# A change to a kernel

A Trainium2 kernel in raw Bass. Each change is traced through the code before it is run; then its result is given, and at the end why.

## The inputs

From the reference program:

~~~python
D_MODEL = 1024
BATCH = 1
SEQ = 512
DEPTH = 2
N_A = (DEPTH + 1) // 2
N_B = DEPTH - N_A
GLA_HEADS = 4
QK_DIM = D_MODEL // 2
V_DIM = D_MODEL
DK = QK_DIM // GLA_HEADS
DV = V_DIM // GLA_HEADS
GATE_RANK = 16
GATE_NORMALIZER = 16.0
CHUNK = 64
A_IN_DIM = 2 * QK_DIM + V_DIM + GATE_RANK + V_DIM
SB_HEADS = 16
SB_HEAD_DIM = D_MODEL // SB_HEADS
SB_DIM = SB_HEADS * SB_HEAD_DIM
Q_BLOCK = 128
N_GROUPS = 4
EXPERTS_PER_GROUP = 4
N_EXPERTS = N_GROUPS * EXPERTS_PER_GROUP
TOP_K = 2
D_EXPERT = D_MODEL // 2
RMS_EPS = 1e-6
kernel_name = "yoco_gla_stickbreaking_hmoe"
_drawn_inputs = setup_inputs
def setup_inputs(seed: int = 0) -> dict:
    key = jax.random.key(seed)
    ks = iter(jax.random.split(key, 32))
    f32 = jnp.float32
    def nrm(shape, scale):
        return jax.random.normal(next(ks), shape, f32) * scale
    def gain(shape):
        return 1.0 + 0.01 * jax.random.normal(next(ks), shape, f32)
    D = D_MODEL
    return {
        "x": jax.random.normal(next(ks), (BATCH, SEQ, D), f32),
        "a_norm": gain((N_A, D)),
        "a_w_in": nrm((N_A, D, A_IN_DIM), D ** -0.5),
        "a_w_gk2": nrm((N_A, GATE_RANK, QK_DIM), GATE_RANK ** -0.5),
        "a_b_gk2": nrm((N_A, QK_DIM), 0.01),
        "a_o_norm": gain((N_A, DV)),
        "a_w_out": nrm((N_A, V_DIM, D), V_DIM ** -0.5),
        "kv_norm": gain((D,)),
        "w_kv": nrm((D, 2 * SB_DIM), D ** -0.5),
        "b_norm": gain((N_B, D)),
        "b_w_q": nrm((N_B, D, SB_DIM), D ** -0.5),
        "b_w_out": nrm((N_B, SB_DIM, D), SB_DIM ** -0.5),
        "m_norm": gain((DEPTH, D)),
        "m_w_group": nrm((DEPTH, D, N_GROUPS), D ** -0.5),
        "m_b_group": nrm((DEPTH, N_GROUPS), 0.01),
        "m_w_expert": nrm((DEPTH, D, N_EXPERTS), D ** -0.5),
        "m_b_expert": nrm((DEPTH, N_EXPERTS), 0.01),
        "m_w_gate": nrm((DEPTH, N_EXPERTS, D, D_EXPERT), D ** -0.5),
        "m_w_up": nrm((DEPTH, N_EXPERTS, D, D_EXPERT), D ** -0.5),
        "m_w_down": nrm((DEPTH, N_EXPERTS, D_EXPERT, D), D_EXPERT ** -0.5),
        "final_norm": gain((D,)),
    }
def setup_inputs(seed=0):
    import zlib
    import numpy as np
    out = dict(_drawn_inputs(seed))
    spreads = {}
    factors = {'a_b_gk2': 3.748,
     'kv_norm': 4.57,
     'b_norm': 7.94,
     'm_b_group': 2.79,
     'm_b_expert': 3.998,
     'final_norm': 5.898}
    for name, (base, spread) in spreads.items():
        noise = np.random.default_rng([zlib.crc32(name.encode()), seed]).standard_normal(out[name].shape)
        drawn = base * np.exp(spread * noise) if base else spread * noise
        out[name] = __import__('jax').numpy.asarray(drawn.astype(out[name].dtype))
    for name, factor in factors.items():
        out[name] = (out[name] * factor).astype(out[name].dtype)
    return out
~~~

## The kernel

This version passes the check below. Parts that the changes do not touch are left out, as marked.

~~~python
from contextlib import ExitStack
import concourse.bass as bass
import numpy as np
from concourse import mybir
F32 = mybir.dt.float32
F32R = mybir.dt.float32r
BF16 = mybir.dt.bfloat16
I32 = mybir.dt.int32
U32 = mybir.dt.uint32
ALU = mybir.AluOpType
ACT = mybir.ActivationFunctionType
AX = mybir.AxisListType
P = 128
D = 1024
T = 512
NT = T // P
KT = D // P
EPS = 1e-6
LAYERS = 2
GH, DK, DV, RANK, CHUNK = 4, 128, 256, 16, 64
# ... lines 21 to 25 left out
SH, SD = 16, 64
PAIRS = SH // 2
# ... lines 28 to 30 left out
ZC = 5 * T // 2
NG, EG = 4, 4
NE = NG * EG
F = 512
# ... lines 35 to 40 stand in the diff
XG = 4
STEPS = 4
# ... lines 43 to 50 stand in the diff
SMALL = 4
class Chain:
    def __init__(self, eng, sem):
        self.eng, self.sem, self.n = eng, sem, 0
    def __call__(self, *instructions):
        for ins in instructions:
# ... lines 57 to 59 left out
def trunk(nc, x, a_norm, a_w_in, a_w_gk2, a_b_gk2, a_o_norm, a_w_out, kv_norm, w_kv, b_norm, b_w_q,
          b_w_out, m_norm, m_w_group, m_b_group, m_w_expert, m_b_expert, m_w_gate, m_w_up, m_w_down,
          final_norm, out):
    with ExitStack() as ctx:
        def sb(name, shape, dt=F32):
            return ctx.enter_context(nc.sbuf_tensor(name, shape, dt))
        def sem(name):
            return ctx.enter_context(nc.semaphore(name))
        rows = nc.dram_tensor("normed_rows", [T, D], F32).ap()
        table = nc.dram_tensor("output_table", [ROWS, D], F32).ap()
        h = sb("h", [P, NT, D])
# ... lines 71 to 81 stand in the diff
        gain = sb("gain", [P, D])
        with nc.sbuf_tensor("pad_r", [P, 14336 + DV], F32R) as pad_r:
            pass
        with nc.sbuf_tensor("pad_b", [P, 2 * (14336 + DV)], BF16) as pad_b:
# ... lines 86 to 88 left out
        ident = sb("ident", [P, P])
        ident_b = sb("ident_b", [P, P], BF16)
        neg_mask = sb("neg_mask", [P, P], BF16)
        before = sb("before", [P, P], BF16)
# ... lines 93 to 109 left out
        gainT = sb("gainT", [P, 5 * KT])
# ... lines 111 to 121 stand in the diff
        qT = region(0, 2048).rearrange("p (h t) -> p h t", h=GH)
# ... lines 123 to 137 left out
        zt = [rawf[:, 5 * T:7 * T], rawf[:, 7 * T:8 * T], gain[:, :]]
# ... lines 139 to 144 stand in the diff
        over_raw = region(9728, BW)
        last_rows = pad[0:CAP, 11776:11776 + T]
        ht_over = [pad_r[:, 12288 + n * BK * CAP:12288 + (n + 1) * BK * CAP].rearrange("p (k c) -> p k c", k=BK) for n in (0, 1)]
# ... lines 148 to 155 stand in the diff
        free = [6144]
# ... lines 157 to 194 left out
        ps = ctx.enter_context(nc.psum_tensor("ps", [P, 8, 512], F32))
        psf = ps[:, :, :].rearrange("p b n -> p (b n)")
# ... lines 197 to 203 stand in the diff
                 "weights_done oT_hi_done hT_out router_loaded rows_stored")
        V = sems("lo_done dve_chain gains_out qk_out lr_ready ms_ready diag_ready xn_ready xT_lo_done h_half gates_in "
                 "gate_abs gate_cum q_dec k_inv gate_toend k_toend att_out state_done og_ready r_ready hT_half "
                 "group_diff second_diff sel_ready places_ready tokens_ready pos_ready last_list combined rstd_ready z_abs L_done L_lo_done oT_lo_done")
        M = sems("gains_tr bc_done blk_used xT_tr lr_done gates_done ktok_tr att_done upd_done inter_done out_half hT_tr logits_done "
# ... lines 209 to 250 stand in the diff
        a_cols = [2 * QK, 0, QK, 2 * QK + BN, G0, G0 + BN]
# ... lines 252 to 257 left out
        def expert_block(layer, kind, e, half):
            w = {"g": m_w_gate, "u": m_w_up, "d": m_w_down}[kind][layer]
            w = w[bass.ds(e, 1), :, :].rearrange("o k n -> (o k) n")
            if kind == "d":
                return w[half * 2 * P:(half + 1) * 2 * P, :].rearrange("(k p) n -> p k n", p=P)
            return w[half * BK * P:(half + 1) * BK * P, :].rearrange("(j p b) n -> p j (b n)", p=P, b=2)
# ... lines 264 to 270 stand in the diff
            return 2 * NT * layer + 2 * j + half + 1
# ... lines 272 to 279 left out
        PART_OF = [2, 0, 1, 0]
# ... lines 281 to 303 left out
        def over_loop(eng, layer, tile):
# ... lines 305 to 309 left out
            with eng.Else():
# ... lines 311 to 321 stand in the diff
                    load(streams[0][0], 0)
# ... lines 323 to 328 left out
            for layer in range(LAYERS):
                for n, src in enumerate(streams[layer]):
                    if layer == 0 and n < 2:
                        continue
                    if layer == 0 and n == A_BLOCKS - 2:
# ... lines 334 to 357 stand in the diff
                else:
                    sp.wait_ge(V["xn_ready"], NT * LAYERS + (1, 3, None, 4)[i])
                sp.dma_start(out[0, i * P:(i + 1) * P, :], xn[:, i, :]).then_inc(out_stored, 16)
# ... lines 361 to 370 stand in the diff
                    return
                for kk in range(BK):
                    n, cols = KT * gain_of(c) + BK * (c % 2) + kk, slice(BN * kk, BN * (kk + 1))
                    ins = se.activation(hi[:, cols], raw_block[:, cols], ACT.Copy, scale=gainT[:, n:n + 1])
                ins.then_inc(A["hi_done"], 1)
# ... lines 376 to 379 left out
            loads = [(gain_rows[KT * n:KT * (n + 1), :], g.rearrange("(k p) -> k p", p=P))
# ... lines 381 to 389 left out
            def rsqrt_first(first, last):
                norms[0] += 1
                act.wait_ge(V["ms_ready"], norms[0])
                se.activation(y1[:, first:last], ms[:, first:last], ACT.Ln).then_inc(A["act_chain"], 1)
# ... lines 394 to 400 stand in the diff
                                  accum_out=ss[:, n:n + 1]).then_inc(A["half_squared"], 1)
# ... lines 402 to 408 left out
                for j in range(NT - 1):
# ... lines 410 to 412 left out
                    act.wait_ge(V["xn_ready"], NT * layer + j + 1)
# ... lines 414 to 420 stand in the diff
                act.wait_ge(V["xn_ready"], NT * (layer + 1))
                act.wait_ge(V["rstd_ready"], layer + 1)
# ... lines 423 to 429 stand in the diff
                se.activation(ex, dd, ACT.Exp).then_inc(A["router_exp"], 1)
            def squares_of(event, i):
                wait_h(act, event, i)
                junk = {0: xn[:, i, :], 2: y_rows[2 * i], 4: region(4096 + D * i, D)}[event]
                se.activation(junk, h[:, i, :], ACT.Square, accum_out=ss[:, i:i + 1]).then_inc(A["ssq_done"], 1)
# ... lines 435 to 510 left out
            def x_hi(S, i):
                for f in (0, 1):
                    act.wait_ge(S["x_tr"], 2 * i + (f + 1))
                    se.copy(xg_hi[:, 4 * f:4 * f + 4, :],
                            ps[:, 4 + f, 0:4 * CAP].rearrange("p (k c) -> p k c", k=4)).then_inc(S["x_hi"], 1)
            def silu(S, i, reuse=True):
# ... lines 517 to 563 stand in the diff
                    e = act.value_load(over[0:1, bass.ds(j, 1)], min_val=0, max_val=NE - 1)
                    x_hi(S, j)
                    for b, (kind, half) in enumerate((k, f) for k in "gud" for f in (0, 1)):
                        if b:
                            act.wait_ge(W["lo"], 6 * j + b)
                        src = expert_block(layer, kind, e, half)
# ... lines 570 to 610 left out
            def weights(q, part):
                if part == 1 and q:
                    act.wait_ge(M["av_done"], q)
                act.wait_ge(M["sums_done"], 3 * q + (2, 1, 3)[part])
                se.activation(wt[:, ZPARTS[part]], z_of(q, part), ACT.Exp).then_inc(A["weights_done"], 1)
# ... lines 616 to 643 left out
            act.wait_ge(V["rstd_ready"], LAYERS + 2)
            act.wait_ge(V["xn_ready"], NT * LAYERS + 2)
            se.activation(xn[:, 2, :], xn[:, 2, :], ACT.Copy, scale=rstd[:, 2:3]).then_inc(A["xn_scaled"], 1)
# ... lines 647 to 654 stand in the diff
                    return
                for kk in range(BK):
                    n, cols = KT * gain_of(c) + BK * (c % 2) + kk, slice(BN * kk, BN * (kk + 1))
                    ins = ve.scalar_tensor_tensor(lo[:, cols], raw_block[:, cols], gainT[:, n:n + 1], hi[:, cols],
                                                  ALU.mult, ALU.subtract)
                ins.then_inc(V["lo_done"], 1)
# ... lines 661 to 706 left out
            def out_tiles(layer):
# ... lines 708 to 734 left out
# ... lines 735 to 741 stand in the diff
                ve.tensor_copy(hT[j % 2][:, BN:D], ps[:, 1, :]).then_inc(V["hT_half"], 1)
# ... lines 743 to 817 left out
            def gated(i):
                for j in range(GH):
                    o = xn[:, i, DV * j:DV * (j + 1)]
                    src = o if i < NT - 1 else o_of(i)[:, DV * j:DV * (j + 1)]
# ... lines 822 to 835 left out
            def x_lo(S, i):
                for f in (0, 1):
                    dve.wait_ge(S["x_hi"], 2 * i + (f + 1))
                    ve.tensor_tensor(xg_lo[:, 4 * f:4 * f + 4, :],
                                     ps[:, 4 + f, 0:4 * CAP].rearrange("p (k c) -> p k c", k=4),
                                     xg_hi[:, 4 * f:4 * f + 4, :], ALU.subtract).then_inc(S["x_lo"], 1)
            def mul(S, i, reuse=True):
                dve.wait_ge(S["silu"], i + 1)
# ... lines 844 to 888 stand in the diff
                    x_lo(S, j)
                    for b in range(6):
                        dve.wait_ge(W["hi"], 6 * j + (b + 1))
# ... lines 892 to 1045 left out
            def oT_lo(q):
                dve.wait_ge(A["oT_hi_done"], q + 1)
                ve.tensor_tensor(xT_lo[:, q, :], ps[:, 7, :], xT_hi[:, q, :], ALU.subtract).then_inc(V["oT_lo_done"], 1)
            def late_parts(q):
                z_abs(q, 1)
                z_abs(q, 2)
# ... lines 1052 to 1058 stand in the diff
            for q in range(PAIRS):
# ... lines 1060 to 1094 left out
        def _(pe):
# ... lines 1096 to 1113 left out
            def rstd_row_sums(event):
                pe.wait_ge(V["diag_ready"], NT * (event // 2 + 1))
                for i in range(NT):
                    ins = te.matmul(ps[:, 6, P * i:P * (i + 1)], neg_one[:, :].bitcast(F32), diag[:, i, :],
                                    start=i == 0, stop=True, skip_group_check=True)
# ... lines 1119 to 1125 stand in the diff
                    for kk in range(BK):
# ... lines 1127 to 1134 left out
                for j in range(NT):
# ... lines 1136 to 1143 left out
                        between_half()
# ... lines 1145 to 1151 stand in the diff
                            part = slice(P * j, P * (j + 1))
# ... lines 1153 to 1210 left out
            for i in range(NT):
# ... lines 1212 to 1231 left out
                for c in (2 * i, 2 * i + 1):
# ... lines 1233 to 1235 left out
                    rows = slice(CHUNK * (c % 2), CHUNK * (c % 2 + 1))
# ... lines 1237 to 1243 left out
            def out_proj(layer):
                c = L_BLOCKS * layer + 12
                def half(j, n, between=lambda: None):
                    if j >= 2:
                        pe.wait_ge(V["h_half"], h_halves(layer, j - 2, n))
# ... lines 1249 to 1255 stand in the diff
                            k, slot = BK * b + kk, split_slot(block)
# ... lines 1257 to 1283 left out
                last = NT - 1
# ... lines 1285 to 1298 left out
                logits(last, range(BK, KT))
# ... lines 1300 to 1310 stand in the diff
                    ins.then_inc(S["x_tr"], 1)
            def up_block(which, half, slot, used):
                for kk in range(BK):
                    k = BK * half + kk
                    wide = slice(BN * kk, BN * (kk + 1))
# ... lines 1316 to 1322 stand in the diff
                        wide = slice(D * kk + BN * n, D * kk + BN * (n + 1))
# ... lines 1324 to 1336 stand in the diff
                    ins = te.matmul(ps[0:CAP, bank, 0:2 * width], row_b[:, n, :], ids_b[:, n, :, 0:width],
                                    start=n == 0, stop=n == 2 * NT - 1)
                ins.then_inc(M["lists_done"], 1)
# ... lines 1340 to 1362 stand in the diff
                    for t in range(NT):
# ... lines 1364 to 1395 stand in the diff
                        if b == 4:
                            pe.wait_ge(S["h_lo"], j + 1)
                        if b < 4:
                            up_block(b // 2, b % 2, b % SPLIT, W["used"])
# ... lines 1400 to 1409 stand in the diff
                for i in tiles:
# ... lines 1411 to 1530 left out
        def _(pool):
# ... lines 1532 to 1578 left out
            def experts(layer):
                I = NE * layer
# ... lines 1581 to 1584 left out
                    ge.tensor_copy(token_now[:, slot:slot + 1], token[:, bass.ds(tile, 1)]).then_inc(S["column"], 1)
# ... lines 1586 to 1591 left out
                def store(S, row):
                    pool.dma_start(table[bass.ds(row, CAP), :], y_sb).then_inc(S["y_stored"], 16)
# ... lines 1594 to 1598 left out
                for i in range(1, NE):
# ... lines 1600 to 1608 stand in the diff
                    column_copy(S, j + NE, 0)
                    pool.wait_ge(S["column"], j + 1)
                    pool.sem_inc(S["column_seen"], 1)
                    gather(S, token_now[:, 0:1], 0)
                    pool.wait_ge(S["y_out"], j + 1)
                    pool.sem_inc(S["out_seen"], 1)
                    store(S, (j + NE) * CAP)
                    pool.wait_ge(S["y_stored"], 16 * j + 16)
                    pool.sem_inc(S["turn"], 1)
                pool.sem_inc(S["turn"], 1)
# ... lines 1619 to 1659 left out
~~~

## The check

Each version is built for the chip and then run in the instruction-level simulator with its race detector on. The run must end, and the outputs must be finite and agree with the reference within bounds. A version can fail by a data race, a semaphore race, a deadlock, NaN or inf, wrong values, a read of memory that it has not written, or a refusal by the build. The simulator fills memory that was never written with NaN and refuses most reads of bytes that still belong to an earlier tile. The race detector takes semaphore waits and drains, with what follows from them, as order. Queue order serves between TensorE's matmuls and transposes, except in the row-tile case below; on another engine it does not order a compute instruction's write after an earlier compute instruction's read, whatever the distance. It also counts as data races, when nothing orders them, two engines on one PSUM bank and 32-partition quadrant, reads included; two matmuls from different row tiles of one tiling mode into one bank and quadrant; and two Pool instructions in which different Q7 cores both read or both write the same 16 partitions, the cores being counted from each operand's start partition. A wait on an engine's compute instruction covers its earlier compute instructions. Most reads of SBUF or PSUM bytes last written under another tensor's name are refused, padding included.

## Change 1, to the kernel above

~~~diff
--- before.py
+++ after.py
@@ -35,6 +35,7 @@
 NR = NG + NE
 CAP = 96
 MAX_OVER = 10
+HALF, REST = 64, CAP - 64
 TILES = NE + MAX_OVER
 ROWS = TILES * CAP
 STEPS_OVER = (T - 1) // CAP
@@ -43,8 +44,8 @@
 BK = 4
 BN = 512
 BW = BK * BN
-RAW, RAW_E = 4, 6
-SPLIT, SPLIT_E = 2, 4
+RAW, PAIR_SLOTS = 4, 6
+SPLIT = 2
 A_BLOCKS = 16
 E_BLOCKS = 6
 L_BLOCKS = A_BLOCKS + NE * E_BLOCKS
@@ -71,11 +72,17 @@
         with nc.sbuf_tensor("xn_r", [P, NT * D], F32R) as xn_r:
             pass
         xn = sb("xn", [P, NT, D])
+        with nc.sbuf_tensor("xT_f", [P, 4, BW], F32) as xT_f:
+            pass
         xT_hi = sb("xT_hi", [P, KT, T], F32R)
         xT_lo = sb("xT_lo", [P, KT, T], F32R)
         raw = sb("raw", [P, RAW, BW])
+        with nc.sbuf_tensor("w_f", [P, 4, BW], F32) as w_f:
+            pass
         w_hi = sb("w_hi", [P, SPLIT, BW], F32R)
         w_lo = sb("w_lo", [P, SPLIT, BW], F32R)
+        with nc.sbuf_tensor("s_f", [P, 2 * ZC], F32) as s_f:
+            pass
         s_hi = sb("s_hi", [P, ZC], F32R)
         s_lo = sb("s_lo", [P, ZC], F32R)
         r_w = sb("r_w", [P, KT, NR])
@@ -111,11 +118,9 @@
         over = sb("over", [1, MAX_OVER + 1], I32)
         def region(start, width):
             return pad[:, start:start + width]
-        raw_slots = [raw[:, s, :] for s in range(RAW)] + [
-            xn[:, 2 * s:2 * s + 2, :].rearrange("p i n -> p (i n)") for s in range(RAW_E - RAW)]
-        hi_slots, lo_slots = ([w[:, s, :] for s in range(SPLIT)] + [
-            x_t[:, BK * s:BK * (s + 1), :].rearrange("p k t -> p (k t)") for s in range(SPLIT_E - SPLIT)]
-            for w, x_t in ((w_hi, xT_hi), (w_lo, xT_lo)))
+        raw_slots = [raw[:, s, :] for s in range(RAW)]
+        hi_slots, lo_slots = ([w[:, s, :] for s in range(SPLIT)] for w in (w_hi, w_lo))
+        pair_slots = [t[:, 2 * n:2 * n + 2, :] for t in (raw, w_f, xT_f) for n in range(2)]
         for layer in range(LAYERS):
             hi_slots.append(pad_r[:, 4096 * layer:4096 * layer + BW])
             lo_slots.append(pad_r[:, 4096 * layer + BW:4096 * layer + 2 * BW])
@@ -139,6 +144,10 @@
         L_hi = [pad_r[:, 12288:12288 + 4 * T], s_hi[:, 0:T], xn_r[:, 4 * T:6 * T]]
         L_lo = [xn_r[:, 0:4 * T], s_lo[:, 0:T], xn_r[:, 6 * T:8 * T]]
         xg = pad[0:CAP, 0:XG * D].rearrange("p (b n) -> p b n", b=XG)
+        sil2, hid2, y2 = region(4096, F - P), region(4608, F - P), region(8192, D - 2 * P)
+        xe = s_f[:, 0:KT * CAP].rearrange("p (k c) -> p k c", k=KT)
+        he = s_f[:, ZC + KT * CAP:ZC + (KT + BK) * CAP]
+        h_last = s_f[:, KT * CAP:(KT + BK) * CAP].rearrange("p (k c) -> p k c", k=BK)
         sil = pad[0:CAP, 4096:4096 + F]
         hid = pad[0:CAP, 4608:4608 + F]
         y_sb = pad[0:CAP, 8192:8192 + D]
@@ -148,8 +157,6 @@
         y_rows = [xn[:, i, :] for i in range(NT)] + [region(D * i, D) for i in range(NT)]
         rstd_row = region(12800, T)
         xg_hi, xg_lo = (t[:, 0:KT * CAP].rearrange("p (k c) -> p k c", k=KT) for t in (s_hi, s_lo))
-        ht_hi, ht_lo = (t[:, KT * CAP:(KT + BK) * CAP].rearrange("p (k c) -> p k c", k=BK)
-                        for t in (s_hi, s_lo))
         lr_hi, lr_lo = (t[:, 0:KT * RANK].rearrange("p (k c) -> p k c", k=KT) for t in (s_hi, s_lo))
         diag = region(13312 + P, NT * P).rearrange("p (i t) -> p i t", i=NT)
         gain_rows = pad[0:5 * KT, 13312:13312 + P]
@@ -197,7 +204,7 @@
         def sems(names):
             return {n: sem(n) for n in names.split()}
         x_loaded = [sem(f"x_loaded{i}") for i in range(NT)]
-        raw_loaded = [sem(f"raw_loaded{i}") for i in range(RAW_E)]
+        raw_loaded = [sem(f"raw_loaded{i}") for i in range(PAIR_SLOTS + RAW // 2)]
         out_stored = sem("out_stored")
         A = sems("gains_loaded small_loaded hi_done act_chain ssq_done rs_first xT_hi_done panel_out lr_hi_done bc_out "
                  "gate_ln gate_exp ktok_out half_squared o_squared xn_scaled router_exp z_exp z_ln "
@@ -209,42 +216,40 @@
                  "ranks_done lists_done last_tr last_done z_half za_done zb_done zg_done sums_done av_done")
         G = sems("consts pool_chain masked sg_ready L_hi_done La_lo_done gain_loaded zeroed over_ended")
         def expert_sems(tag, own):
-            names = f"x_loaded0 x_tr x_hi x_lo silu mul h_tr h_hi h_lo y_out y_stored {own}"
+            names = f"x_loaded0 x_tr silu mul h_tr y_out y_stored {own}"
             return {n: sem(f"{tag}_{n}") for n in names.split()}
-        E = expert_sems("first", "x_loaded1 x_loaded2 x_loaded3")
+        E = expert_sems("first", "x_loaded1 x_loaded2 x_loaded3 x_in h_in")
         GATHERS = NE // XG + 2
-        O = [expert_sems(f"over{l}", "turn out_seen column column_seen") for l in range(LAYERS)]
+        O = [expert_sems(f"over{l}", "turn out_seen column column_seen x_hi x_lo h_hi h_lo") for l in range(LAYERS)]
         OW = [{n: sem(f"over{l}_w_{n}") for n in "loaded hi lo used".split()}
               for l in range(LAYERS)]
         block = ctx.enter_context(nc.Block())
         ve, se, te, ge = nc.vector, nc.scalar, nc.tensor, nc.gpsimd
         def number(c, g=0):
             return STEPS * E_BLOCKS * g + c
-        def expert_part(c):
-            return c % L_BLOCKS - A_BLOCKS, c // L_BLOCKS
+        def splits(c):
+            return c + 1 - c // L_BLOCKS * NE * E_BLOCKS
         def raw_slot(c):
-            e = expert_part(c)[0]
-            return e % RAW_E if e >= 0 else (e + A_BLOCKS) % RAW
-        def raw_loads(c, g=0):
-            e, layer = expert_part(c)
-            both = (NE * E_BLOCKS // RAW_E, A_BLOCKS // RAW if raw_slot(c) < RAW else 0)
-            n = sum(both) * layer + (e // RAW_E + both[1] if e >= 0 else (e + A_BLOCKS) // RAW)
-            return 16 * (STEPS * E_BLOCKS // RAW_E * g + (n + 1))
+            return c % L_BLOCKS % RAW
+        def raw_of(c):
+            layer, n = divmod(c, L_BLOCKS)
+            i = (0, PAIR_SLOTS, 1, PAIR_SLOTS + 1)[n % RAW]
+            return raw_loaded[i], 16 * (n // RAW + 1) + (PAIR_LOADS + DENSE_LOADS if i < 2 else DENSE_LOADS) * layer
+        def pair_of(layer, p, g=0):
+            i = p % PAIR_SLOTS
+            before = PAIR_LOADS * layer + (DENSE_LOADS * (layer + 1) if i < 2 else 0)
+            return raw_loaded[i], before + 32 * (STEPS * E_BLOCKS // 2 // PAIR_SLOTS * g + (p // PAIR_SLOTS + 1))
         def split_slot(c):
-            e, layer = expert_part(c)
-            if e >= 0:
-                return (1, 0, 2, 3)[e % SPLIT_E]
-            n = e + A_BLOCKS
-            return n if n < 2 else SPLIT_E + layer if n in (2, 14) else SPLIT_E + 1 - layer if n == 15 else (n + 1) % 2
-        def last_before(c, slot):
-            return next((b for b in range(c - 1, -1, -1) if slot(b) == slot(c)), -1)
-        def raw_before(c):
-            return last_before(c, raw_slot)
-        def split_before(c):
-            return last_before(c, split_slot)
+            layer, n = divmod(c, L_BLOCKS)
+            return n if n < 2 else SPLIT + layer if n in (2, 14) else SPLIT + 1 - layer if n == 15 else (n + 1) % 2
+        def used_before_split(c):
+            layer, n = divmod(c, L_BLOCKS)
+            if n < 2 and layer:
+                return L_BLOCKS - 4
+            same = [L_BLOCKS * l + m for l in range(layer + 1) for m in range(A_BLOCKS) if L_BLOCKS * l + m < c]
+            return max((b + 1 for b in same if split_slot(b) == split_slot(c)), default=0)
         def gain_of(c):
-            e, layer = expert_part(c)
-            n = e + A_BLOCKS
+            layer, n = divmod(c, L_BLOCKS)
             return None if n >= 12 else 0 if layer == 0 else 2 if n < 8 else 3
         def panel(w, col, k0):
             return w[k0 * P:(k0 + BK) * P, col:col + BN].rearrange("(k p) n -> p k n", p=P)
@@ -264,7 +269,9 @@
         def blocks_of(layer):
             return layer * L_BLOCKS + A_BLOCKS
         LOOPS = (NE - 4) // STEPS
+        PAIR_LOADS, DENSE_LOADS = NE * E_BLOCKS // 2 // PAIR_SLOTS * 32, A_BLOCKS // RAW * 16
         LAST = 4 + E_BLOCKS * (NE - 2)
+        Y_STORES = 6
         def out_banks(j, half):
             return ps[:, 4 + 2 * (j % 2) + half, :]
         def h_halves(layer, j, half):
@@ -311,11 +318,28 @@
                 eng.nop()
         @block.sync
         def _(sp):
-            def load(src, c, g=0):
-                if raw_before(c) >= 0:
-                    sp.wait_ge(V["lo_done"], number(raw_before(c) + 1, g))
-                sp.dma_start(raw_slots[raw_slot(c)].rearrange("p (k n) -> p k n", n=src.shape[2]),
-                             src).then_inc(raw_loaded[raw_slot(c)], 16)
+            def load(src, c):
+                layer, n = divmod(c, L_BLOCKS)
+                if n >= RAW:
+                    sp.wait_ge(V["lo_done"], splits(c - RAW))
+                elif layer:
+                    sp.wait_ge(M["blk_used"], L_BLOCKS - 12 + 2 * (n // 2 + 1))
+                sp.dma_start(raw_slots[raw_slot(c)].rearrange("p (k n) -> p k n", n=src.shape[2]), src).then_inc(raw_of(c)[0], 16)
+            def load_pair(layer, p, blocks, g=0):
+                B = blocks_of(layer)
+                if p >= PAIR_SLOTS:
+                    sp.wait_ge(M["blk_used"], number(B + 2 * (p - PAIR_SLOTS) + 2, g))
+                elif p < 2:
+                    sp.wait_ge(V["lo_done"], splits(B - 3 + 2 * p))
+                else:
+                    sp.wait_ge(M["blk_used"], B - 2 if p < 4 else B)
+                for n, src in enumerate(blocks):
+                    sp.dma_start(pair_slots[p % PAIR_SLOTS][:, n, :].rearrange("p (k n) -> p k n", n=src.shape[2]),
+                                 src).then_inc(pair_of(layer, p)[0], 16)
+            def load_up(layer, p, e, half, g=0):
+                load_pair(layer, p, [expert_block(layer, kind, e, half) for kind in "gu"], g)
+            def load_down(layer, p, e, g=0):
+                load_pair(layer, p, [expert_block(layer, "d", e, half) for half in (0, 1)], g)
             for i in range(NT):
                 sp.dma_start(h[:, i, :], x[0, i * P:(i + 1) * P, :]).then_inc(x_loaded[i], 16)
                 if i == 0:
@@ -334,24 +358,24 @@
                         sp.wait_ge(V["og_ready"], NT)
                     load(src, layer * L_BLOCKS + n)
                 B = blocks_of(layer)
-                for n, (kind, half) in enumerate((k, f) for k in "gu" for f in (0, 1)):
-                    if layer and n == 0:
-                        sp.wait_ge(M["av_done"], PAIRS)
-                    load(expert_block(layer, kind, 0, half), B + n)
-                sp.wait_ge(A["rows_stored"], 16 * NT * (layer + 1))
+                if layer:
+                    sp.wait_ge(M["av_done"], PAIRS)
                 for half in (0, 1):
-                    load(expert_block(layer, "g", 1, half), B + 4 + half)
-                sp.wait_ge(E["x_loaded0"], 16 * (GATHERS * layer + 1))
-                def step(e, c, g=0, last=False):
-                    for n, (kind, d) in enumerate((("u", 0), ("d", -1), ("d", 0) if last else ("g", 1))):
-                        for half in (0, 1):
-                            load(expert_block(layer, kind, e + d, half), c + 2 * n + half, g)
+                    load_up(layer, half, 0, half)
+                def step(e, k, g=0):
+                    p = 3 * k - 1
+                    load_up(layer, p, e, 0, g)
+                    load_up(layer, p + 1, e, 1, g)
+                    if isinstance(e, int) and e == 1:
+                        sp.wait_ge(E["x_loaded0"], 16 * (GATHERS * layer + 1))
+                    load_down(layer, p + 2, e - 1, g)
                 for e in (1, 2):
-                    step(e, B + E_BLOCKS * e)
+                    step(e, e)
                 with sp.Fori(0, LOOPS) as g:
-                    for k in range(STEPS):
-                        step(STEPS * g + (k + 3), B + E_BLOCKS * (k + 3), g)
-                step(NE - 1, B + LAST + 2, last=True)
+                    for k in range(3, 3 + STEPS):
+                        step(STEPS * g + k, k, g)
+                step(NE - 1, NE - 1)
+                load_down(layer, 3 * NE - 1, NE - 1)
             for i in range(NT):
                 if i == 2:
                     sp.wait_ge(A["xn_scaled"], LAYERS + 1)
@@ -361,10 +385,10 @@
             sp.wait_ge(out_stored, 16 * NT)
         @block.scalar
         def _(act):
-            def split(c, g=0):
-                act.wait_ge(raw_loaded[raw_slot(c)], raw_loads(c, g))
-                if split_before(c) >= 0:
-                    act.wait_ge(M["blk_used"], number(split_before(c) + 1, g))
+            def split(c):
+                act.wait_ge(*raw_of(c))
+                if used_before_split(c):
+                    act.wait_ge(M["blk_used"], used_before_split(c))
                 hi, raw_block = hi_slots[split_slot(c)], raw_slots[raw_slot(c)]
                 if gain_of(c) is None:
                     se.copy(hi, raw_block).then_inc(A["hi_done"], 1)
@@ -394,7 +418,6 @@
                 act.wait_ge(A["act_chain"], norms[0])
                 se.activation(y0[:, first:last], y1[:, first:last], ACT.Exp, scale=-0.5).then_inc(A["rs_first"], 1)
             def out_tiles(layer):
-                B = blocks_of(layer)
                 def squares(j, first, last, n):
                     act.wait_ge(V["h_half"], h_halves(layer, j, last // BN - 1))
                     se.activation(xn[:, j, first:last], h[:, j, first:last], ACT.Square,
@@ -414,7 +437,6 @@
                     rows_out(j)
                 j = NT - 1
                 squares(j, 0, BN, j)
-                split(B)
                 hT_out(j, BN)
                 squares(j, BN, D, j + 1)
                 rsqrt_first(j, NT)
@@ -423,7 +445,6 @@
                 se.activation(xn[:, j, :], xn[:, j, :], ACT.Copy, scale=rstd[:, j:NT]).then_inc(A["xn_scaled"], 1)
                 act.wait_ge(A["xn_scaled"], layer + 1)
                 rows_out(j)
-                split(B + 1)
                 act.wait_ge(V["group_diff"], layer + 1)
                 se.activation(gd, gd, ACT.Exp).then_inc(A["router_exp"], 1)
                 act.wait_ge(V["second_diff"], layer + 1)
@@ -517,47 +538,35 @@
                 if reuse:
                     act.wait_ge(S["mul"], i)
                 se.activation(sil, ps[0:CAP, 0, :], ACT.Silu).then_inc(S["silu"], 1)
-            def h_hi(S, i, out=ht_hi):
+            def h_hi(S, i, out):
                 act.wait_ge(S["h_tr"], i + 1)
                 se.copy(out, ps[:, 6, 0:BK * CAP].rearrange("p (k c) -> p k c", k=BK)).then_inc(S["h_hi"], 1)
-            def y_out(S, i, stored=None):
+            def silu_of_parts(i, used, g=0, reuse=True):
+                act.wait_ge(M["blk_used"], number(used, g))
+                if reuse:
+                    act.wait_ge(E["mul"], i)
+                se.activation(sil2[:, 0:2 * P], ps[:, 0, 0:2 * P], ACT.Silu)
+                se.activation(sil2[:, 2 * P:3 * P], ps[:, 1, 0:P], ACT.Silu).then_inc(E["silu"], 1)
+            def y_out_of_parts(i, used, g=0, stored=None):
+                act.wait_ge(M["blk_used"], number(used, g))
                 if stored is not None:
-                    act.wait_ge(S["y_stored"], 16 * stored)
+                    act.wait_ge(E["y_stored"], 16 * Y_STORES * stored)
+                se.copy(y2, psf[:, 1024:1024 + D - 2 * P]).then_inc(E["y_out"], 1)
+            def y_out(S, i):
                 se.copy(y_sb, psf[0:CAP, 1024:2048]).then_inc(S["y_out"], 1)
             def experts(layer):
                 B, I = blocks_of(layer), NE * layer
                 se.preload_act_table_set("silu_and_others")
-                split(B + 2)
-                split(B + 3)
-                x_hi(E, I)
-                split(B + 4)
-                split(B + 5)
-                silu(E, I, layer > 0)
-                x_hi(E, I + 1)
-                split(B + 6)
-                split(B + 7)
-                def step(i, c, g, more, first=False):
-                    split(c + 4, g)
-                    split(c + 5, g)
-                    silu(E, i)
-                    if first:
-                        h_hi(E, i - 1)
-                    split(c + 6, g)
-                    split(c + 7, g)
-                    if more:
-                        x_hi(E, i + 1)
-                        split(c + 8, g)
-                        split(c + 9, g)
-                    else:
-                        act.wait_ge(M["blk_used"], number(c + 6, g))
-                    y_out(E, i - 1, None if isinstance(i, int) and i == 1 else i - 1 - layer)
-                    h_hi(E, i)
+                silu_of_parts(I, B + 4, 0, layer > 0)
+                def step(i, c, g):
+                    silu_of_parts(i, c + 4, g)
+                    y_out_of_parts(i - 1, c + 6, g, None if isinstance(i, int) and i == 1 else i - 1 - layer)
                 for k in range(2):
-                    step(I + 1 + k, B + 4 + E_BLOCKS * k, 0, True, first=k == 0)
+                    step(I + 1 + k, B + 4 + E_BLOCKS * k, 0)
                 with act.Fori(0, LOOPS) as g:
                     for k in range(2, 2 + STEPS):
-                        step(STEPS * g + (I + 1 + k), B + 4 + E_BLOCKS * k, g, True)
-                step(I + NE - 1, B + LAST, 0, False)
+                        step(STEPS * g + (I + 1 + k), B + 4 + E_BLOCKS * k, g)
+                step(I + NE - 1, B + LAST, 0)
                 S, W = O[layer], OW[layer]
                 def tile(j):
                     act.wait_ge(S["turn"], j + 1)
@@ -647,8 +656,8 @@
         @block.vector
         def _(dve):
             link = Chain(dve, V["dve_chain"])
-            def split(c, g=0):
-                dve.wait_ge(A["hi_done"], number(c + 1, g))
+            def split(c):
+                dve.wait_ge(A["hi_done"], splits(c))
                 lo, hi, raw_block = lo_slots[split_slot(c)], hi_slots[split_slot(c)], raw_slots[raw_slot(c)]
                 if gain_of(c) is None:
                     ve.tensor_tensor(lo, raw_block, hi, ALU.subtract).then_inc(V["lo_done"], 1)
@@ -735,7 +744,6 @@
                 dve.wait_ge(A["half_squared"], squared + NT)
                 link(ve.tensor_scalar(ms[:, NT:NT + 1], ss[:, j:NT], 1.0 / D, EPS, ALU.mult, ALU.add))
                 times_gain(0)
-                split(B)
                 logits_in(j - 1)
                 add(j, 1)
                 dve.wait_ge(M["hT_tr"], (NT + 1) * (layer + 1))
@@ -844,45 +852,55 @@
                 if reuse:
                     dve.wait_ge(S["h_tr"], i)
                 ve.tensor_tensor(hid, sil, ps[0:CAP, 1, :], ALU.mult).then_inc(S["mul"], 1)
-            def h_lo(S, i, out=ht_lo, hi=ht_hi):
+            def x_in(i):
+                for f in (0, 1):
+                    dve.wait_ge(E["x_tr"], 2 * i + (f + 1))
+                    ve.tensor_copy(xe[:, 4 * f:4 * f + 4, :],
+                                   ps[:, 4 + f, 0:4 * CAP].rearrange("p (k c) -> p k c", k=4)).then_inc(E["x_in"], 1)
+            def mul_of_parts(i, reuse=True):
+                dve.wait_ge(E["silu"], i + 1)
+                if reuse:
+                    dve.wait_ge(E["h_tr"], i)
+                ve.tensor_tensor(hid2[:, 0:2 * P], sil2[:, 0:2 * P], ps[:, 0, 2 * P:4 * P], ALU.mult)
+                ve.tensor_tensor(hid2[:, 2 * P:3 * P], sil2[:, 2 * P:3 * P], ps[:, 1, P:2 * P], ALU.mult).then_inc(E["mul"], 1)
+            def h_in(i):
+                dve.wait_ge(E["h_tr"], i + 1)
+                ve.tensor_copy(he, ps[:, 6, 0:3 * P]).then_inc(E["h_in"], 1)
+            def h_in_by_token(i):
+                dve.wait_ge(E["h_tr"], i + 1)
+                for b in range(2):
+                    ve.tensor_copy(h_last[:, b:BK:2, 0:HALF], ps[:, 6, P * b:P * (b + 1)].rearrange("p (s t) -> p s t", s=2))
+                ve.tensor_copy(h_last[:, :, HALF:CAP],
+                               ps[:, 6, 2 * P:3 * P].rearrange("p (k t) -> p k t", k=BK)).then_inc(E["h_in"], 1)
+            def h_lo(S, i, out, hi):
                 dve.wait_ge(S["h_hi"], i + 1)
                 ve.tensor_tensor(out, ps[:, 6, 0:BK * CAP].rearrange("p (k c) -> p k c", k=BK), hi,
                                  ALU.subtract).then_inc(S["h_lo"], 1)
             def experts(layer):
                 B, I = blocks_of(layer), NE * layer
-                split(B + 1)
-                split(B + 2)
-                x_lo(E, I)
-                split(B + 3)
+                x_in(I)
                 overflow_places(layer)
-                split(B + 4)
-                split(B + 5)
-                dve.wait_ge(M["blk_used"], B + 4)
-                mul(E, I, layer > 0)
-                x_lo(E, I + 1)
+                mul_of_parts(I, layer > 0)
+                x_in(I + 1)
                 token_weights(layer)
-                split(B + 6)
-                split(B + 7)
-                def step(i, c, g, more, first=False):
-                    for n in range(4, 8):
-                        split(c + n, g)
-                        if first and n == 5:
-                            h_lo(E, i - 1)
-                    mul(E, i)
+                def step(i, first=False, last=False):
+                    if first:
+                        h_in(i - 1)
+                    mul_of_parts(i)
                     if first:
                         dve.wait_ge(M["last_tr"], layer + 1)
                         ve.tensor_copy(last_rows, ps[0:CAP, 7, :]).then_inc(V["last_list"], 1)
-                    if more:
-                        x_lo(E, i + 1)
-                        split(c + 8, g)
-                        split(c + 9, g)
-                    h_lo(E, i)
+                    if last:
+                        h_in_by_token(i)
+                    else:
+                        x_in(i + 1)
+                        h_in(i)
                 for k in range(2):
-                    step(I + 1 + k, B + 4 + E_BLOCKS * k, 0, True, first=k == 0)
+                    step(I + 1 + k, first=k == 0)
                 with dve.Fori(0, LOOPS) as g:
                     for k in range(2, 2 + STEPS):
-                        step(STEPS * g + (I + 1 + k), B + 4 + E_BLOCKS * k, g, True)
-                step(I + NE - 1, B + LAST, 0, False)
+                        step(STEPS * g + (I + 1 + k))
+                step(I + NE - 1, last=True)
                 S, W = O[layer], OW[layer]
                 def tile(j):
                     dve.wait_ge(S["turn"], j + 1)
@@ -1052,7 +1070,7 @@
                 log_om(q, 1)
                 L_lo_part(q, 1)
             router_weights(1)
-            dve.wait_ge(V["lo_done"], B + 14)
+            dve.wait_ge(V["lo_done"], splits(B + 13))
             z_abs(0, 0)
             log_om(0, 0)
             late_parts(0)
@@ -1119,7 +1137,7 @@
                 ins.then_inc(M["bc_done"], 1)
             def dense_first(p, c, turn, event, first, between, between_half, behind=lambda i: None):
                 def half(j, n):
-                    pe.wait_ge(V["lo_done"], c + n + 1)
+                    pe.wait_ge(V["lo_done"], splits(c + n))
                     pe.wait_ge(V["xT_lo_done"], XT[turn] + j + 1)
                     if event == 2 and j >= 2:
                         pe.wait_ge(V["combined"], added(0, NT - 1, 2))
@@ -1145,7 +1163,7 @@
                     half(j, 1)
             def dense(p, c, feature_major):
                 for n in (0, 1):
-                    pe.wait_ge(V["lo_done"], c + n + 1)
+                    pe.wait_ge(V["lo_done"], splits(c + n))
                     for kk in range(BK):
                         k = BK * n + kk
                         for j in range(4):
@@ -1249,7 +1267,7 @@
                     for b in (0, 1):
                         block = c + 2 * n + b
                         if j == 0:
-                            pe.wait_ge(V["lo_done"], block + 1)
+                            pe.wait_ge(V["lo_done"], splits(block))
                             if n == 0:
                                 pe.wait_ge(V["xT_lo_done" if layer == 0 else "oT_lo_done"], XT[1] + KT if layer == 0 else PAIRS)
                         for kk in range(BK):
@@ -1300,11 +1318,11 @@
             def pair_columns(k):
                 first = 2 * P * (k // 2) + k % 2
                 return slice(first, first + 2 * P - 1, 2)
-            def x_transposed(S, i, slot, loads, reuse=True):
+            def x_transposed(S, i, slot, loads, reuse=None):
                 pe.wait_ge(S[f"x_loaded{slot}"], 16 * loads)
                 for f in (0, 1):
-                    if reuse:
-                        pe.wait_ge(S["x_lo"], 2 * i + (f - 1))
+                    if reuse is not None:
+                        pe.wait_ge(reuse, 2 * i + (f - 1))
                     for k in range(4):
                         ins = te.transpose(ps[:, 4 + f, CAP * k:CAP * (k + 1)],
                                            xg[:, slot, pair_columns(4 * f + k)], ident[0:CAP, 0:CAP])
@@ -1316,7 +1334,7 @@
                     ins = three(ps[0:CAP, which, :], xg_hi[:, k, :], xg_lo[:, k, :], hi_slots[slot][:, wide],
                                 lo_slots[slot][:, wide], start=k == 0, stop=k == KT - 1)
                 ins.then_inc(used, 1)
-            def down_block(half, slot, used, a_hi=ht_hi, a_lo=ht_lo):
+            def down_block(half, slot, used, a_hi, a_lo):
                 for kk in range(2):
                     k = 2 * half + kk
                     for n in range(2):
@@ -1324,13 +1342,18 @@
                         ins = three(ps[0:CAP, 2 + n, :], a_hi[:, k, :], a_lo[:, k, :], hi_slots[slot][:, wide],
                                     lo_slots[slot][:, wide], start=k == 0, stop=k == BK - 1)
                 ins.then_inc(used, 1)
-            def h_transposed(S, i, reuse=True):
+            def h_transposed(S, i):
                 pe.wait_ge(S["mul"], i + 1)
-                if reuse:
-                    pe.wait_ge(S["h_lo"], i)
                 for k in range(BK):
                     ins = te.transpose(ps[:, 6, CAP * k:CAP * (k + 1)], hid[:, P * k:P * (k + 1)], ident[0:CAP, 0:CAP])
                 ins.then_inc(S["h_tr"], 1)
+            def h_transposed_of_parts(i, reuse=True):
+                pe.wait_ge(E["mul"], i + 1)
+                if reuse:
+                    pe.wait_ge(E["h_in"], i)
+                for n in range(3):
+                    ins = te.transpose(ps[:, 6, P * n:P * (n + 1)], hid2[:, P * n:P * (n + 1)], ident[:, :])
+                ins.then_inc(E["h_tr"], 1)
             def lists(n_lists, bank, width):
                 pe.wait_ge(V["places_ready"], n_lists)
                 for n in range(2 * NT):
@@ -1340,23 +1363,52 @@
             def experts(layer):
                 B, I = blocks_of(layer), NE * layer
                 first_load = GATHERS * layer + 1
-                def up(i, c, g=0, reuse=True, parts=range(4)):
-                    pe.wait_ge(E["x_lo"], 2 * i + 2)
-                    for n in parts:
+                def column_tiles(bank, ks, last_k, stationary, weights, width):
+                    for kind, parts in enumerate((2, 4)):
+                        rows = P // parts
+                        for k in ks:
+                            for n in range(parts):
+                                ins = te.matmul(ps[rows * n:rows * (n + 1), bank + kind, 0:width // parts],
+                                                stationary(k, kind), weights(k, parts, n),
+                                                start=k == 0, stop=k == last_k, skip_group_check=True)
+                    ins.then_inc(M["blk_used"], 2)
+                def up(i, p, g=0, reuse=True, pairs=range(2)):
+                    pe.wait_ge(E["x_in"], 2 * i + 2)
+                    for n in pairs:
                         if n == 0 and reuse:
-                            pe.wait_ge(E["silu"], i)
-                        if n == 2 and reuse:
                             pe.wait_ge(E["mul"], i)
-                        pe.wait_ge(V["lo_done"], number(c + n + 1, g))
-                        up_block(n // 2, n % 2, split_slot(c + n), M["blk_used"])
-                def down(i, c, g=0):
-                    pe.wait_ge(E["h_lo"], i + 1)
-                    for n in range(2):
-                        pe.wait_ge(V["lo_done"], number(c + n + 1, g))
-                        down_block(n, split_slot(c + n), M["blk_used"])
-                x_transposed(E, I, 0, first_load, layer > 0)
-                up(I, B, 0, layer > 0)
-                x_transposed(E, I + 1, 1, first_load)
+                        pe.wait_ge(*pair_of(layer, p + n, g))
+                        w = pair_slots[(p + n) % PAIR_SLOTS]
+                        def x_block(k, kind):
+                            return xe[:, k, HALF * kind:HALF + REST * kind]
+                        def w_block(k, parts, part):
+                            first = BN * (k % BK) + BN // parts * part
+                            return w[:, :, first:first + BN // parts]
+                        column_tiles(0, range(BK * n, BK * (n + 1)), KT - 1, x_block, w_block, 2 * F)
+                def down(i, p, g=0):
+                    pe.wait_ge(E["h_in"], i + 1)
+                    pe.wait_ge(*pair_of(layer, p, g))
+                    w = pair_slots[p % PAIR_SLOTS]
+                    def h_block(k, kind):
+                        first = 2 * P + REST * k if kind else P * (k % 2) + HALF * (k // 2)
+                        return he[:, first:first + (REST if kind else HALF)]
+                    def w_block(k, parts, part):
+                        first = D * (k % 2) + D // parts * part
+                        return w[:, k // 2, first:first + D // parts]
+                    column_tiles(2, range(BK), BK - 1, h_block, w_block, D)
+                def down_by_token(i, p):
+                    pe.wait_ge(E["h_in"], i + 1)
+                    pe.wait_ge(*pair_of(layer, p))
+                    w = pair_slots[p % PAIR_SLOTS]
+                    for k in range(BK):
+                        for n in range(2):
+                            first = D * (k % 2) + BN * n
+                            ins = te.matmul(ps[0:CAP, 2 + n, :], h_last[:, k, :], w[:, k // 2, first:first + BN],
+                                            start=k == 0, stop=k == BK - 1)
+                    ins.then_inc(M["blk_used"], 2)
+                x_transposed(E, I, 0, first_load, E["x_in"] if layer else None)
+                up(I, 0, 0, layer > 0)
+                x_transposed(E, I + 1, 1, first_load, E["x_in"])
                 lists(2 * layer + 2, 7, MAX_OVER)
                 def last_transposed():
                     pe.wait_ge(V["last_list"], 2 * layer + 1)
@@ -1364,32 +1416,32 @@
                         ins = te.transpose(ps[0:CAP, 7, P * t:P * (t + 1)], at_row[:, t, :], ident[:, :])
                     ins.then_inc(M["last_tr"], 1)
                 def step(g, k, first=False):
-                    i, c = STEPS * g + (I + 1 + k), B + 4 + E_BLOCKS * k
+                    i, p = STEPS * g + (I + 1 + k), 2 + E_BLOCKS // 2 * k
                     if first:
-                        up(i, c, g, parts=(0, 1))
-                        h_transposed(E, i - 1, layer > 0)
-                        up(i, c, g, parts=(2, 3))
+                        up(i, p, g, pairs=(0,))
+                        h_transposed_of_parts(i - 1, layer > 0)
+                        up(i, p, g, pairs=(1,))
                         last_transposed()
                     else:
-                        up(i, c, g)
-                    x_transposed(E, i + 1, (k + 2) % XG, g + (first_load + (k + 2) // XG))
-                    down(i - 1, c + 4, g)
-                    h_transposed(E, i)
+                        up(i, p, g)
+                    x_transposed(E, i + 1, (k + 2) % XG, g + (first_load + (k + 2) // XG), E["x_in"])
+                    down(i - 1, p + 2, g)
+                    h_transposed_of_parts(i)
                 for k in range(2):
                     step(0, k, first=k == 0)
                 with pe.Fori(0, LOOPS) as g:
                     for k in range(2, 2 + STEPS):
                         step(g, k)
-                i, c = I + NE - 1, B + LAST
-                up(i, c)
-                down(i - 1, c + 4)
-                h_transposed(E, i)
+                i, p = I + NE - 1, 2 + E_BLOCKS // 2 * (NE - 2)
+                up(i, p)
+                down(i - 1, p + 2)
+                h_transposed_of_parts(i)
                 S, W = O[layer], OW[layer]
                 def tile(j):
                     pe.wait_ge(E["y_out"], NE * (layer + 1) - 1)
-                    pe.wait_ge(E["h_lo"], NE * (layer + 1))
+                    pe.wait_ge(E["h_in"], NE * (layer + 1))
                     pe.wait_ge(S["turn"], j + 1)
-                    x_transposed(S, j, 0, j + 1, False)
+                    x_transposed(S, j, 0, j + 1)
                     pe.wait_ge(S["x_lo"], 2 * j + 2)
                     for b in range(6):
                         pe.wait_ge(W["lo"], 6 * j + (b + 1))
@@ -1400,10 +1452,10 @@
                         else:
                             down_block(b - 4, b % SPLIT, W["used"], *ht_over)
                         if b == 3:
-                            h_transposed(S, j, False)
+                            h_transposed(S, j)
                     pe.wait_ge(S["y_out"], j + 1)
                 over_loop(pe, layer, tile)
-                down(i, c + 6)
+                down_by_token(i, p + 3)
             def last_to_tokens(layer, tiles):
                 pe.wait_ge(V["last_list"], 2 * layer + 2)
                 pe.wait_ge(E["y_out"], NE * (layer + 1))
@@ -1600,9 +1652,14 @@
                     if i + XG + 1 < NE:
                         gather_next(i + XG + 1)
                     pool.wait_ge(E["y_out"], I + i)
-                    store(E, (i - 1) * CAP)
-                pool.wait_ge(E["y_stored"], 16 * (NE - 1) * (layer + 1))
-                pool.wait_ge(V["lo_done"], blocks_of(layer) + NE * E_BLOCKS)
+                    for n in range(2):
+                        pool.dma_start(table[bass.ds((i - 1) * CAP, HALF), D // 2 * n:D // 2 * (n + 1)],
+                                       y2[HALF * n:HALF * (n + 1), 0:D // 2]).then_inc(E["y_stored"], 16)
+                    for n in range(4):
+                        pool.dma_start(table[bass.ds((i - 1) * CAP + HALF, REST), D // 4 * n:D // 4 * (n + 1)],
+                                       y2[REST * n:REST * (n + 1), D // 2:D - 2 * P]).then_inc(E["y_stored"], 16)
+                pool.wait_ge(E["y_stored"], 16 * Y_STORES * (NE - 1) * (layer + 1))
+                pool.wait_ge(E["x_tr"], 2 * (I + NE))
                 pool.wait_ge(G["zeroed"], 16 * (MAX_OVER + 1))
                 S = O[layer]
                 def tile(j):
~~~

### Trace

1. The diff, in order.
- Constants: `HALF, REST = 64, 32`; six `PAIR_SLOTS`; `SPLIT_E` and `RAW_E` go.
- Aliases `xT_f`, `w_f` and `s_f` (F32) lie over `xT_hi/lo`, `w_hi/lo` and `s_hi/lo`.
- New views: `sil2`, `hid2`, `y2` in `pad`, and `xe`, `he`, `h_last` in `s_f`.
- Semaphores: `raw_loaded` becomes 8 entries; E loses `x_hi x_lo h_hi h_lo` and gains `x_in h_in`.
- SP: `load_pair` does two DMAs of 16 each on one semaphore.
- ACT: expert splits, `x_hi` and `h_hi` go from the expert steps; only `silu_of_parts` and `y_out_of_parts` remain there.
- DVE: `x_in`, `mul_of_parts`, `h_in`, `h_in_by_token`.
- PE: plain F32 column tiles into banks 0 to 3; three transposes into bank 6.
- Pool: six stores per expert.

2. Are the aliases read under the name that wrote them? `xT_f` is 4*2048*4 = 32 KiB, which equals `xT_hi` plus `xT_lo` at 16 KiB each. `w_f` matches likewise. `s_f` is 2*1280 words. Pair slots 2 to 5 are written by DMA as `w_f` and `xT_f`, and PE reads them through the same list. `xe` is 0:768, `h_last` 768:1152 and `he` 2048:2432, each written and read as `s_f`. This closes.

3. Is the up layout right? For kind 0, n = 0 and 1 write rows 0:64 and 64:128 of bank 0, 512 columns, being gate 256 and up 256 from `w[:, :, first:first+256]`. Kind 1 writes four row groups of 32 in bank 1, gate 128 and up 128. `silu_of_parts` reads 0:256 and 0:128; `mul_of_parts` reads 256:512 and 128:256. These match. Each output is at most one bank. The column tiles start at 0/64 or 0/32/64/96, and by the Trainium skill's PSUM page a first matmul clears only the quadrants it writes, so `start=k == 0` in one tile leaves the others alone.

4. Is the down layout right? Transpose n=0 gives columns 0:64 for k=0 and 64:128 for k=2; n=1 gives k=1 and k=3. `h_block` starts at 128*(k%2)+64*(k//2), so 0, 128, 64, 192 for k=0..3. The rest starts at 256+32k. Weights come from `w[:, k//2, 1024*(k%2)+...]`, matching the "d" halves. The result is 512 columns in bank 2 and 256 in bank 3, and `psf[:, 1024:1792]` covers both. The stores place 64-row halves at column 512n and 32-row quarters at 256n. `h_in_by_token` puts s=0 at k=b and s=1 at k=b+2. All agree.

5. Pair counts. Each layer has 48 pairs over 6 slots, 8 loads each, 32 per load, so `PAIR_LOADS` = 256. `DENSE_LOADS` = 4*16 = 64. Pair 0 in layer 0 waits 0+64+32 = 96, after four dense loads on `raw_loaded[0]`. Pair 6 waits 128. Each wait takes the full total of both DMAs. Reuse of a slot at p=6 waits `blk_used` B+2, the end of pair 0. Closed.

6. Overflow against the last down. The last pair is p=47, slot 5, the upper half of `xT_f`. Overflow writes `w_hi/w_lo` and 0:768 of each s tensor, away from slot 5 and `h_last`. `turn` follows `y_stored` for 15 experts, which follows down(14), queued after up(15). That closes the reuse of slot 3 and `xe`.

7. Banks 0 and 1: can up(i+1) overwrite them under a reader? It waits `E["mul"]` for i, and `mul` itself follows `silu`. Both readers are done.

8. Banks 2 and 3: what keeps down(i) from overwriting them before ACT's `y_out_of_parts(i-1)` has read them? In the old code ACT ran `y_out(E, i - 1, ...)` and then `h_hi(E, i)`; DVE's `h_lo` waited `h_hi`, and PE's `down` waited `E["h_lo"]` i+1. That chain ordered the read before the write. The diff removes `h_hi` from ACT for these experts.

9. Now take layer 0, down(1) against y_out(0). ACT's first step is silu(1), then wait `blk_used` for down(0), then `se.copy(y2, psf[:, 1024:1024 + D - 2 * P])` with `y_out` to 1. PE runs up(1), x_transposed(2), down(0), h_tr(1); next up(2), x_transposed(3), down(1).
- up(2) waits `x_in` 6, pair loads and `mul` 2. mul(1) waits silu 2, which ACT issues before y_out(0), so it does not cover the copy.
- x_transposed(3) waits `x_in` 5 and 6, both done by DVE's x_in(2), which waits only `x_tr`.
- down(1) waits `h_in` 2: DVE's `h_in(1)` waits `h_tr` 2, which waits `mul` 2.
- down(1) also waits its pair load, whose SP wait is on `blk_used`, `lo_done` or the gather, never on ACT's `y_out`.
None of these contains y_out(0).

10. Could Pool supply the order? Pool does wait `E["y_out"]` at I+i, but PE's only direct path from Pool in these steps is `x_loaded`. `gather_next(i + XG + 1)` precedes that wait, so the gather of i+5 follows at most the previous turn's wait, y_out(i-2). A middle trip i transposes tile i+2 before down(i); its gather comes from Pool turn i-3 and carries y_out(i-5) at best. It does not reach y_out(i-1). `silu(i+1)` is queued after y_out(i-1), but PE meets it only through h_transposed(i+1), which comes after down(i).

11. `y2` itself has `E["y_stored"]` 96*stored before rewriting: y_out(1) waits 96, six stores of 16. That side closes. `sil2` is rewritten only after `mul` i, and `hid2` after `h_tr` i. Bank 6 waits `h_in` i.

12. Weighing: layouts, aliases and counts hold. The open item is PE writing banks 2 and 3, all quadrants, in down(i) while ACT's copy of down(i-1) is unordered with it. The intervening up block may make it finish early in time, but the detector needs a chain of waits, and the printed lines give none from expert 1 on. The forecast is a data race on PSUM between TensorE and ScalarE.

Verdict before the run: it fails with a data race (chance of passing: 8 in 100).

### Result

The version failed with a data race.

~~~text
PsumBankConflict: PSUM bank conflict (core 0): PE WRITE(ps) and the earlier Activation READ(ps) both use PSUM bank 2, partitions 0-31, and nothing orders them: the earlier instruction is Activation instruction #159 and engine PE is only synchronized with Activation instructions through #158.
Prior Instruction I-720 : ACT TensorCopy wait:S[blk_used]>=26 out=[dt.float32@pad_set+8192:[[14592, 128], [1, 768]]] in=[dt.float32@ps_set+1024:[[4096, 128], [1, 768]]]  update:S[first_y_out]++1
Current Instruction I-4260 :  PE Matmult wait:S[raw_loaded1]>=128 out=[dt.float32@ps_set+1024:[[4096, 64], [1, 512]]] in=[dt.float32@raw_set+4096:[[8192, 128], [1, 512]], dt.float32@s_f_set+2048:[[2560, 128], [1, 64]]] start_tensor_calc=True stop_tensor_calc=False tile_size=(128, 64) tile_position=(0, 0) 
~~~

## Trying a fix

Steps 8 to 10 found this: PE's I-4260, a `down` on bank 2, lacks a wait for `first_y_out`, which ACT's I-720 increments (#159 against #158). `down_by_token` has the same gap when no overflow tile runs; both need `y_out` at i.

~~~diff
--- before.py
+++ after.py
@@ -1387,4 +1387,6 @@
                         column_tiles(0, range(BK * n, BK * (n + 1)), KT - 1, x_block, w_block, 2 * F)
                 def down(i, p, g=0):
+                    if not isinstance(i, int) or i > 0:
+                        pe.wait_ge(E["y_out"], i)
                     pe.wait_ge(E["h_in"], i + 1)
                     pe.wait_ge(*pair_of(layer, p, g))
@@ -1398,4 +1400,5 @@
                     column_tiles(2, range(BK), BK - 1, h_block, w_block, D)
                 def down_by_token(i, p):
+                    pe.wait_ge(E["y_out"], i)
                     pe.wait_ge(E["h_in"], i + 1)
                     pe.wait_ge(*pair_of(layer, p))
~~~

`y_out_of_parts(i - 1)` raises `y_out` to i, so both writers of banks 2 and 3 now follow its read. That copy needs only down(i-1) and stores through expert i-2, both ahead of down(i), so no cycle is expected. Layer 1 starts at 16, which `last_to_tokens` already requires. The remaining risk is a second fault in the new aliases, stores or left-out lines. Chance of passing: 77 in 100.

The patched version passed the check.

The pass confirms that the added waits order `down` after the ACT read, and that no deadlock follows. They cure the fault; the patched version was not run on a chip. The overlap of a down block with the previous copy, and with the `y_stored` wait before it, is given up. No run tested the `down_by_token` hunk alone. The forecast's "needs only" omits silu(i), queued ahead of the copy; its `blk_used` and `mul` also precede down(i).

## Why change 1 failed

The rule that decides is the check's, and the PSUM page of the Trainium skill gives it too: two engines on one bank and quadrant need order. Before the change, `h_hi` stood behind the copy in ACT's queue and reached PE through `h_lo`. The page says that the chip does not arbitrate, so a late copy, possible because from expert 1 on it also waits on `y_stored`, would collide or read overwritten sums. Harm depends on timing.

The trace in hindsight. The forecast of the trace was right. Step 9 decided it, with step 8 naming the lost `h_hi` chain; both hold. Step 10 leans on the body of `gather_next`, and step 6 on the parts of the overflow loop that are left out. The patched version's pass supports, in the simulator, the layouts, aliases and pair counts of steps 2 to 5. The trace did not name `down_by_token`, which has the same gap when no overflow tile runs.

To carry over. When a change drops an instruction or moves it to another engine, list what else the old engine did earlier in its queue. Check that each read or write once ordered through the removed semaphore is still ordered before the next access that conflicts with it. In PSUM that is any access by another engine to the same bank and quadrant.
